# A change to a kernel

A Trainium2 kernel in raw Bass. Each change is traced through the code before it is run; then its result is given, and at the end why.

## The inputs

From the reference program:

~~~python
D_MODEL = 1024
BATCH = 1
SEQ = 1024
DEPTH = 1
DEC_BATCH = 8
DEC_SEQ = 8
PAST_LEN = 256
PAGE_SIZE = 128
POOL_WIDTH = D_MODEL // 4
SGU_WIDTH = D_MODEL // 4
ATT_WIDTH = D_MODEL // 2
MIX_WIDTH = POOL_WIDTH + SGU_WIDTH + ATT_WIDTH
POOL_WINDOWS = (2, 4, 8, 16)
POOL_GROUPS = len(POOL_WINDOWS)
POOL_GROUP_DIM = POOL_WIDTH // POOL_GROUPS
POOL_WMAX = max(POOL_WINDOWS)
POOL_BUF = POOL_WMAX - 1
SGU_GROUPS = 4
SGU_GROUP_DIM = SGU_WIDTH // SGU_GROUPS
SGU_CHUNK = 128
N_HEADS = 8
HEAD_DIM = ATT_WIDTH // N_HEADS
N_KV = 2
REP = N_HEADS // N_KV
N_BRANCH = 3
CMP_BLOCK = 32
CMP_HIDDEN = 2 * HEAD_DIM
SEL_BLOCK = 64
CMP_PER_SEL = SEL_BLOCK // CMP_BLOCK
N_SEL = 16
WINDOW = 512
Q_BLOCK = 128
FORCED_SCORE = 1e4
IN_WIDTH = POOL_WIDTH + 2 * SGU_WIDTH + ATT_WIDTH + N_BRANCH * 2 * N_KV * HEAD_DIM + N_HEADS * N_BRANCH
N_BUCKETS = 32
REL_MAX_DIST = 128
N_EXPERTS = 16
N_GROUPS = 4
EXPERTS_PER_GROUP = N_EXPERTS // N_GROUPS
TOP_K = 2
D_EXPERT = 512
LN_EPS = 1e-5
~~~

The reference program's inputs, by name, type and shape:

~~~text
x_prompt: float32 [1, 1024, 1024]
x_sample: float32 [8, 8, 1024]
cache_cmp_kv: float32 [1, 20, 128, 2, 2, 64]
cache_sel_kv: float32 [1, 20, 128, 2, 2, 64]
state_win_kv: float32 [1, 8, 256, 2, 2, 64]
state_pool: float32 [1, 8, 15, 256]
page_table: int32 [8, 2]
c_prompt: float32 [1, 1024]
c_sample: float32 [8, 1024]
w_in: float32 [1, 1024, 2072]
w_out: float32 [1, 1024, 1024]
pool_w: float32 [1, 4, 64, 64]
pool_scale: float32 [1, 256]
sgu_ln_g: float32 [1, 256]
sgu_ln_b: float32 [1, 256]
sgu_w: float32 [1, 4, 128, 128]
sgu_b: float32 [1, 4, 128]
cmp_pe: float32 [1, 2, 32, 64]
cmp_w1: float32 [1, 2, 2048, 128]
cmp_w2: float32 [1, 2, 128, 64]
rel_bias: float32 [32, 8]
w_mod: float32 [1, 1024, 6144]
b_mod: float32 [1, 6144]
ln_g: float32 [1, 2, 1024]
ln_b: float32 [1, 2, 1024]
router_w: float32 [1024, 16]
router_b: float32 [16]
moe_w_gate: float32 [1, 16, 1024, 512]
moe_w_up: float32 [1, 16, 1024, 512]
moe_w_down: float32 [1, 16, 512, 1024]
~~~

## The kernel

This version passes the check below. Parts that the changes do not touch are left out, as marked.

~~~python
import math
from contextlib import ExitStack
import numpy as np
import concourse.bass as bass
from concourse import mybir
F32, F32R, BF16, I32 = mybir.dt.float32, mybir.dt.float32r, mybir.dt.bfloat16, mybir.dt.int32
ALU, ACT, AX = mybir.AluOpType, mybir.ActivationFunctionType, mybir.AxisListType
P = 128
D = 1024
KT = D // P
SEQ, NB, JS = 1024, 8, 8
NS = NB * JS
NP_TILES = SEQ // P
NT = NP_TILES + 1
# ... lines 15 to 32 left out
NE, DE, MB = 16, 512, 128
# ... lines 34 to 59 left out
X1_ = L_ + 3 * PART
def keep_busy(c, pe, bank, count):
    for _ in range(count):
        pe.transpose(c.bank(bank)[:, 0:P], c.ident, c.ident)
def tile_rows(i):
    return P if i < NP_TILES else NS
def bucket(dist):
    n = np.maximum(dist, 0)
    half = NBUCK // 2
    nf = np.maximum(n, 1).astype(np.float32)
    large = half + (np.log(nf / np.float32(half)) / np.float32(math.log(128 / half)) * np.float32(NBUCK - half)).astype(np.int32)
    return np.where(n < half, n, np.minimum(large, NBUCK - 1))
def constants():
    c = {}
    r = np.arange(P)
    ident = np.eye(P)
    c["ident"] = ident
    dist = 1023 - np.arange(TABW)
    oh = np.zeros((NBUCK + 1, TABW))
    ok = dist >= 0
    oh[bucket(dist)[ok], np.arange(TABW)[ok]] = 1
    oh[NBUCK, ~ok] = 1
    c["onehot"] = oh
    tril = (r[:, None] <= r[None, :]).astype(float)
    s = np.arange(P) % NS
    blk = np.zeros((P, NS))
    blk[:NS] = (s[:NS, None] // JS == s[None, :NS] // JS)
    rep = np.zeros((P, NS))
    rep[:JS] = np.arange(JS)[:, None] == np.arange(NS)[None, :] % JS
    c["cph1"] = np.concatenate((tril, blk, rep), 1)
    share = np.zeros((P, 2, 16))
    for g, w in enumerate(WINDOWS):
        share[HD * (g % 2):HD * (g % 2) + HD, g // 2, :] = 1 / np.minimum(w, np.arange(16) + 1)
    c["share"] = share.reshape(P, 32)
    b4, rr, jj = r // 32, r % 32 // JS, r % JS
    selg = np.zeros((P, 2, P))
    for half in range(2):
        selg[(4 * half + b4) * JS + jj, half, r] = 1
    rowm = np.zeros((P, 2, NH, 3))
    for g in range(2):
        rowm[r, g, 4 * g + rr, :] = 1
    mine = np.zeros((P, 2, NB, JS))
    for half in range(2):
        mine[r, half, 4 * half + b4, :] = 1
    c["cph2"] = np.concatenate([a.reshape(P, -1) for a in (selg, rowm, mine, (1 - mine) * NEG)], 1)
    c["cph3"] = np.where(r[None, :] <= r[:, None], NEG, 0.0)
    strict = (r[:, None] < r[None, :]).astype(float)
    cols = [np.tile(NE - np.arange(NE), (P, 1)), np.tile(4 - np.arange(4), (P, 1)),
            np.tile(np.append(-1, MB * np.arange(1, 9)), (P, 1)), strict,
            np.tile(MB * (np.arange(NE)[:, None] > np.arange(NE)[None, :]).reshape(1, -1), (P, 1)),
            np.tile(r, (P, 1)), np.tile(P * np.arange(NT), (P, 1)), r[:, None]]
    c["cph4"] = np.concatenate(cols, 1)
    return {k: np.ascontiguousarray(v, np.float32) for k, v in c.items()}
CONST_SHAPES = {"ident": (P, P), "onehot": (NBUCK + 1, TABW), "cph1": (P, P + 2 * NS), "share": (P, 32),
                "cph2": (P, 2 * P + 48 + 4 * NS), "cph3": (P, P),
                "cph4": (P, NE + 4 + 9 + P + NE * NE + P + NT + 1)}
class Chip:
    pass
def allocate(c, drop, *tensors):
    for _ in range(drop):
        c.stacks.pop().close()
    c.stacks.append(ExitStack())
    return [c.stacks[-1].enter_context(c.nc.sbuf_tensor(name, [P, n], kind)) for name, n, kind in tensors]
def memory_mixer(c):
    c.h_hi, c.h_lo, c.b_parts, gap, c.l_parts = allocate(
        c, 0, ("h_hi", HALF_H, F32R), ("h_lo", HALF_H, F32R), ("b_parts", 2 * KT * 408, F32R),
        ("gap", KT * TOK - 2 * KT * 408, F32), ("l_parts", NH * D, F32R))
    c.low, = allocate(c, 1, ("low", L_, F32))
    c.high, = allocate(c, 0, ("high", ZR_ - L_, F32))
    c.top, = allocate(c, 0, ("top", END_ - ZR_, F32))
def memory_attention(c):
    c.score_parts, = allocate(c, 1, ("score_parts", 4 * SEQ + 2 * D, F32R))
def memory_output(c):
    c.wo_parts, c.mix_parts, c.high = allocate(
        c, 2, ("wo_parts", 2 * KT * D, F32R), ("mix_parts", 4 * D, F32R), ("high_2", 5 * D + P, F32))
def memory_routing(c):
    c.raw, c.work = allocate(c, 2, ("raw", 3 * PART, F32), ("work", 2 * D + 2 * DE, F32))
    c.w_hi, c.w_lo01 = allocate(c, 0, ("w_hi", 4 * PART, F32R), ("w_lo01", 2 * PART, F32R))
    c.scratch, c.scratch_16 = allocate(c, 0, ("scratch", 7168, F32), ("scratch_16", 4608, BF16))
def memory_experts(c):
# ... lines 140 to 146 stand in the diff
    c.keep = ctx.enter_context(nc.sbuf_tensor("keep", [P, KEEP], F32))
    c.psum = ctx.enter_context(nc.psum_tensor("psum", [P, 8 * 512], F32))
    c.sem = lambda name: ctx.enter_context(nc.semaphore(name))
    c.early = []
    def early_sem(name):
        c.early.append(nc.alloc_semaphore(name))
        return c.early[-1]
    c.early_sem = early_sem
    def view(off, *dims):
        n = 1
        for d in dims:
            n *= d
        at, home = (0, c.low) if off < L_ else (L_, c.high) if off < ZR_ else (ZR_, c.top)
        a = home[:, off - at:off - at + n]
        names = "abcd"[:len(dims)]
        if len(dims) == 1:
            return a
        lhs = " ".join(names)
        return a.rearrange(f"p ({lhs}) -> p {lhs}", **{k: d for k, d in zip(names, dims)})
    c.view = view
    c.bank = lambda b, n=512: c.psum[:, b * 512:b * 512 + n]
    keep = c.keep
    c.ident = keep[:, 0:P]
    c.gates = keep[:, P:P + 216].rearrange("p (a b) -> p a b", a=NT)
    c.xw = keep[:, P + 216:P + 234].rearrange("p (a b) -> p a b", a=NT)
    c.misc = keep[:, P + 234:KEEP]
    c.page = ctx.enter_context(nc.sbuf_tensor("page", [1, NB * NPAGE], I32))
    c.dest_i = ctx.enter_context(nc.sbuf_tensor("dest_i", [P, NT, 2], I32))
    c.dest_y = ctx.enter_context(nc.sbuf_tensor("dest_y", [P, NT, 2], I32))
    c.ids_i = ctx.enter_context(nc.sbuf_tensor("ids_i", [P, MAX_SLOTS + 1], I32))
    c.id_now = ctx.enter_context(nc.sbuf_tensor("id_now", [P, 1], I32))
    c.slot_e = ctx.enter_context(nc.sbuf_tensor("slot_e", [1, MAX_SLOTS], I32))
    c.start_e = ctx.enter_context(nc.sbuf_tensor("start_e", [1, NE + 1], I32))
    c.stacks = []
    memory_mixer(c)
    c.mod_d = nc.dram_tensor("mod_d", (9, 6 * D), F32).ap()
    c.tab_d = nc.dram_tensor("tab_d", (NH, TROWS, TABW), F32).ap()
    c.h2_d = nc.dram_tensor("h2_d", (TOK, D), F32).ap()
    c.y_d = nc.dram_tensor("y_d", ((MAX_SLOTS + 2) * MB, D), F32).ap()
    c.x1_d = nc.dram_tensor("x1_d", (TOK, D), F32).ap()
    c.mix = view(MIX_, KT, TOK)
    c.bias, c.bias_c = view(BIAS_, NH, NEAR), view(L_, NH, NC_P)
    c.qT = view(QT_, 4, TOK)
    c.k_raw, c.k_sample, c.k_first = view(KT_, 2, SEQ), view(KT_ + 2 * SEQ, 2, NS), view(K0_, 2, P)
    c.vs = view(VS_, NT, 2, 2, HD)
    c.modw = [view(W_ + 4 * D * n, 4, D) for n in range(4)] + [view(ZR_, 4, D)]
    c.modb = view(ZR_ + 4 * D, 6, MQ)
    c.cT = view(ZR_ + 4 * D + 6 * MQ, KT, 32)
    c.ln1_g = view(ZR_ + 4 * D + 7 * MQ, MQ)
    c.ln1_b = c.modb[:, 0, :]
    c.page_nat = [view(ZR_ + 512 * b, 2, 4, HD) for b in range(NB)]
    c.page_nat_in = [early_sem(f"page_nat_in{b}") for b in range(NB)]
    c.pe_n, c.pe_in = c.misc[:, 144:272], early_sem("pe_in")
    o = W_ + 2 * KT * 2 * 2 * (NC_P + NC_S * NB)
    c.cmp_w1 = view(o, 2, CB // 2, P)
    c.cmp_w2 = view(o + 4096, 2, HD)
    c.cmp_rows = [view(KVR_ + 512 * n, 2, 4, HD) for n in range(4)]
    c.cw_in = early_sem("cw_in")
    c.cmp_rows_in = [early_sem(f"cmp_rows_in{n}") for n in range(4)]
    c.modT = c.misc[:, 0:144].rearrange("p (a b) -> p a b", a=2 * KT)
    c.modw_in = [c.sem(f"modw_in{s}") for s in range(5)]
    c.modb_in, c.mod_half_done = c.sem("modb_in"), c.sem("mod_half_done")
    c.mods_ready, c.mods_out = c.sem("mods_ready"), c.sem("mods_out")
    c.fold_step, c.ln1_in = early_sem("fold_step"), early_sem("ln1_in")
    c.w_in_in = [early_sem(f"w_in_in{n}") for n in range(6)]
    c.out_done, c.cph_in = c.sem("out_done"), c.sem("cph_in")
    c.out_total = 0
    c.raw_in, c.lo_done, c.reloads = [[c.sem(f"raw_in{p}_{h}") for h in range(2)] for p in range(3)], [c.sem(f"lo_done{p}") for p in range(3)], c.sem("reloads")
    o = 0
    c.pool_w = view(S1_, 2, HD); o += 2 * HD
    c.pool_sc = view(S1_ + o, 2); o += 2
    c.sgu_wT = view(S1_ + o, 4, P); o += 4 * P
    c.sgu_wS = view(S1_ + o, 4, NS); o += 4 * NS
    c.sgu_b = view(S1_ + o, 2, P); o += 2 * P
    c.lnv_g = view(S1_ + o, PW)
    c.lnv_b = view(S1_ + o + PW, PW)
    c.p_last, c.p_new = c.lnv_g, c.lnv_b; o += 2 * PW
    c.pbuf = view(S1_ + o, PW); o += PW
    c.st = view(S1_ + o, 24); o += 24
    c.vn = [view(S1_ + o + PW * s, PW) for s in range(2)]
# ... lines 227 to 252 left out
def mod_vector(c, dve, v):
# ... lines 254 to 259 left out
    if v == 4:
# ... lines 261 to 263 left out
        shift, scale, offset = c.modb[:, 3, :], c.ln1_g, c.ln1_b
# ... lines 265 to 267 left out
        ins = dve.tensor_tensor(m, m, scale, ALU.mult)
    ins.then_inc(c.mods_ready, 1)
def mod_bias_load(c, pool, first, count):
    for q in range(4):
        src = bass.AP(tensor=c.t["b_mod"].tensor, offset=first * D + MQ * q, ap=[[0, 9], [D, count], [1, MQ]])
        pool.dma_start(c.modb[32 * q:32 * q + 9, first:first + count, :], src).then_inc(c.modb_in, 16)
# ... lines 274 to 301 left out
def weight_unit(c, u):
    for st, units in enumerate((A_UNITS, B_UNITS, C_UNITS)):
        n = u - FIRST_UNIT[st]
        if n < units:
            ks = slice(n * KT // units, (n + 1) * KT // units)
            return c.w_raw[st][:, ks, :], [a[:, ks, :] for a in c.w_parts[st]]
# ... lines 308 to 312 left out
def block_projection(c):
    nc, t, sem = c.nc, c.t, c.early_sem
    smp = NP_TILES
# ... lines 316 to 329 left out
    stats, mv, rstd = c.st[:, 0:6], c.st[:, 8:10], c.st[:, 12:13]
# ... lines 331 to 336 left out
    (xT_ready, hx_act, hx_dve, h_hi, h_lo, w_hi, w_lo, z_ready, z_act, z_dve, kT_ready, kT_evac, st_ready, sqrt_done,
     vn_ready, sg_ready, sg_evac, link) = (sem(n) for n in (
# ... lines 339 to 353 left out
    with nc.Block() as block:
        @block.sync
        def _(sp):
            w_src = t["w_in"][0].rearrange("(k p) n -> p k n", p=P)
            def load_x(i):
# ... lines 359 to 361 left out
                src = t["x_prompt"][0, i * P:(i + 1) * P, :] if i < smp else t["x_sample"].rearrange("b j d -> (b j) d")
# ... lines 363 to 432 left out
        def _(pool):
            def store_a(i):
                T, s = tile_rows(i), i % 2
                pool.wait_ge(z_act, i + 1)
                for name, br, at in (("cmp", 0, 0), ("sel", 1, 2 * P)):
                    if i < smp:
# ... lines 439 to 443 left out
            def store_b(i):
# ... lines 445 to 447 left out
                if i < smp:
# ... lines 449 to 452 left out
                if 4 <= i < smp:
# ... lines 454 to 457 left out
                if i == smp:
# ... lines 459 to 477 left out
            pool.dma_start(t["o_sgu_s"][0].rearrange("b j w -> (b j) w"), c.vn[smp % 2][0:NS, :]).then_inc(sgv_out, 16)
# ... lines 479 to 493 left out
        def _(pe):
# ... lines 495 to 540 left out
            def natural(n):
                st, i = n // NT, n % NT
# ... lines 543 to 545 left out
                hi, lo = c.w_parts[st]
                units = (A_UNITS, B_UNITS, C_UNITS)[st]
                for k in range(KT):
                    if n == 0 and k == 4:
                        transposes(1)
                    if st == 0 and k % 4 == 0:
                        pe.wait_ge(h_lo, 2 * i + 1 + k // 4)
                    if i == 0 and k * units % KT == 0:
                        pe.wait_ge(w_lo, FIRST_UNIT[st] + k * units // KT + 1)
                    for left, right in ((0, hi), (0, lo), (1, hi)):
                        mm = pe.matmul(stage_bank(n)[0:T, 0:WIDTHS[st]], h_parts[left][:, k, at:at + T], right[:, k, :],
                                       start=(k == 0 and left == 0 and right is hi), stop=(k == KT - 1 and left == 1))
                mm.then_inc(z_ready, 1)
            def keys(n):
                st, i = n // NT, n % NT
# ... lines 561 to 564 left out
                src = kv_b[i % 2] if st else kv_a[i % 2][:, 2 * P:]
                pe.transpose(c.bank(6)[:, 0:T], src[0:T, :], c.ident[0:T, 0:T]).then_inc(kT_ready, 1)
            def gating(i):
# ... lines 568 to 573 left out
                w = c.sgu_wT if i < smp else c.sgu_wS
# ... lines 575 to 639 left out
            for n in range(3 * NT):
                st, i = n // NT, n % NT
                natural(n)
                if st == 0 and i + 2 < NT:
# ... lines 644 to 646 left out
                if st == 2 and i >= 1:
# ... lines 648 to 650 left out
            for n in range(N_GROUPS_T):
                group(n)
                if n == 0:
                    gating(smp)
# ... lines 655 to 666 left out
        def _(act):
# ... lines 668 to 684 left out
            def h_part(i):
# ... lines 686 to 690 left out
                if i < smp:
                    for k in range(4):
                        a = act.activation(h[:, k, :], c.bank(2 * (i % 2))[:, k * P:(k + 1) * P], ACT.Identity,
                                           bias=c.modT[:, k, 0:1], scale=c.modT[:, KT + k, 0:1])
# ... lines 695 to 717 left out
            for n in range(2 * NT):
                st, i = n // NT, n % NT
# ... lines 720 to 722 left out
                if st == 0:
# ... lines 724 to 753 left out
            for n in range(N_GROUPS_T):
                if n >= 2:
                    for j, w in enumerate(CUTS):
# ... lines 757 to 761 left out
                        else:
                            act.activation(c.qT[:, n - 4, toks], piece_bank(pc)[:, 0:w], ACT.Identity, scale=SCALE)\
# ... lines 764 to 776 left out
        def _(dve):
            links = [0]
            def linked(ins):
                links[0] += 1
                ins.then_inc(link, 1)
                dve.wait_ge(link, links[0])
# ... lines 783 to 786 left out
            def h_values(i):
# ... lines 788 to 791 left out
                if i < smp:
# ... lines 793 to 797 left out
                for half in range(2):
# ... lines 799 to 801 left out
                    scale, shift = (c.modT[:, KT * v + 4 * half:KT * v + 4 * half + 4, 1:9].unsqueeze(3).to_broadcast([P, 4, NB, JS])
                                    for v in (1, 0))
                    linked(dve.tensor_tensor(dst, src, scale, ALU.mult))
# ... lines 805 to 812 left out
            def keys_out(n):
                st, i = n // NT, n % NT
                T = tile_rows(i)
                dve.wait_ge(kT_ready, n + 1)
                dst = c.k_first[:, st, :] if i == 0 else c.k_raw[:, st, i * P:i * P + T] if i < smp else c.k_sample[:, st, :]
                dve.tensor_copy(dst, c.bank(6)[:, 0:T]).then_inc(kT_evac, 1)
            def gated(i):
# ... lines 820 to 822 left out
                if i < smp:
# ... lines 824 to 916 left out
            for n in range(2 * NT):
                st, i = n // NT, n % NT
                if st == 0 and i + 2 < NT:
# ... lines 920 to 924 left out
                if st == 0 and 3 <= i < 3 + B_UNITS:
                    part_low(FIRST_UNIT[1] + i - 3)
                if st == 1 and i in (3, 4):
                    part_low(FIRST_UNIT[2] + i - 3)
                if st == 1 and i == 5:
# ... lines 930 to 942 left out
            for n in range(N_GROUPS_T):
                if n == 0:
                    mod_vector(c, dve, 5)
                    gated(smp)
# ... lines 947 to 1072 left out
def block_prompt_attention(c):
    nc, t, sem = c.nc, c.t, c.sem
# ... lines 1075 to 1112 left out
    (s_ps, s_ev, e_ev, t_ps, r_dve, r_act, v_ps, o_ev, cs_ev, ce_ev, cn_ev, cf_ev, wide, window_set, link, zero_set) = (
        sem(n) for n in ("ps_ps", "ps_ev", "pexp_ev", "pt_ps", "pr_dve", "pr_act", "pv_ps", "po_ev", "cs_ev", "ce_ev",
                         "cn_ev", "cf_ev", "cf_wide", "window_set", "p_link", "pc_zero"))
# ... lines 1116 to 1156 left out
    def key_groups(n):
        return [(br, 2 * (n - first) + m) for br, first in first_key_step.items() if first <= n < first + 2 for m in range(2)]
    out_step = place["sample", 5] + 6
    for n in range(N + 4):
# ... lines 1161 to 1172 left out
        if is_last_pair(n - 3):
            turn_number(("scale", prompt_at(n - 3) // 4), True)
# ... lines 1175 to 1194 left out
    with nc.Block() as block:
        @block.sync
        def _(sp):
# ... lines 1198 to 1209 left out
            first = (NE + 2) * MB
            sp.dma_start(c.y_d[first:].rearrange("(n p) d -> p n d", p=P),
                         c.view(BIAS_, D).unsqueeze(1).to_broadcast([P, MAX_SLOTS - NE, D])).then_inc(unused_out, 16)
            sp.dma_start(t["o_y_p"][0], row_broadcast(t["ln_b"], D, D, SEQ)).then_inc(filled, 16)
# ... lines 1214 to 1222 left out
        def _(pe):
# ... lines 1224 to 1336 left out
            def sample_out():
# ... lines 1338 to 1366 left out
            def scale_turn(b):
                what = ("scale", b)
# ... lines 1369 to 1374 left out
            for n in range(N + 4):
# ... lines 1376 to 1400 left out
                if n == out_step:
                    sample_out()
# ... lines 1403 to 1407 left out
        def _(pool):
# ... lines 1409 to 1417 left out
            for b in range(2 * NP_TILES):
                pool.wait_ge(cf_ev, b + 1)
                if b >= 2:
                    pool.wait_ge(t_ps, number["scale", b - 2] + 1)
                pool.tensor_copy(cf_wide[b % 2], cf[b % 2].unsqueeze(2).to_broadcast([P, NH, HD])).then_inc(wide, 1)
        @block.scalar
        def _(act):
            def exponentials(n):
# ... lines 1426 to 1434 left out
                for g in range(2):
                    act.wait_ge(s_ev, 2 * (first_piece[n + 1] - 1) + g + 1)
                    x = pb[n % 3][:, g, 0:w]
                    act.activation(x, x, ACT.Exp, bias=mx[:, at + g:at + g + 1], scale=-1.0, accum_out=sums[g]).then_inc(e_ev, 1)
            def key_high(part):
                br, half = part // 2, part % 2
# ... lines 1441 to 1476 left out
            for n in range(N + 5):
# ... lines 1478 to 1483 left out
                if is_last_pair(n - 4):
                    b = prompt_at(n - 4) // 4
                    what = ("scale", b)
# ... lines 1487 to 1506 left out
        def _(dve):
            links = [0]
            def linked(ins):
                links[0] += 1
                ins.then_inc(link, 1)
                dve.wait_ge(link, links[0])
# ... lines 1513 to 1557 left out
            def branch_result(b):
                i, br = TILE_ORDER[b // 2], b % 2
                dve.wait_ge(r_act, act_upto[number["scale", b] + 1])
# ... lines 1561 to 1633 left out
            def sample_out():
# ... lines 1635 to 1644 left out
            def key_low(part):
                br, half = part // 2, part % 2
                dve.wait_ge(k_hi_set, part + 1)
# ... lines 1648 to 1663 left out
            for n in range(N + 5):
# ... lines 1665 to 1693 left out
                if n == out_step:
                    sample_out()
# ... lines 1696 to 1707 left out
def block_output(c):
    nc, t, sem = c.nc, c.t, c.sem
    o = W_ + KT * D
    g1, scale2, shift2, lng, lnb, t0, t2_even, squares = (c.view(o + D * n, D) for n in range(8))
    t2 = [t2_even, c.view(W_, D)]
    scale2s, shift2s = (c.view(L_ + D * n, D) for n in (0, 1))
    st = c.view(o + 8 * D, 24)
    g1s = squares
# ... lines 1716 to 1725 left out
    total, less, less32, var, rstd, eps = (st[:, 4 * n:4 * n + 1] for n in range(6))
# ... lines 1727 to 1729 left out
    (o_ps, o_ev, mean_ready, var_ready, x1_ready, h2_ready, t_ps, t_ev, r_ps, r_ev, link) = (
        sem(n) for n in ("oo_ps", "oo_ev", "o_mean", "o_var", "x1_ready", "h2_ready", "ot_ps", "ot_ev", "r_ps", "r_ev", "o_link"))
    wo_hi, wo_lo, mix_hi, mix_lo, squared, eps_set = (sem(n) for n in ("wo_hi", "wo_lo", "mix_hi", "mix_lo", "o_squared", "o_eps"))
    p_ev, s_ps, pick_set = sem("o_parts"), sem("o_sums"), sem("o_pick")
    smp = NP_TILES
    tiles = (smp,) + tuple(range(smp))
    with nc.Block() as block:
        @block.sync
        def _(sp):
# ... lines 1739 to 1741 left out
            def load_x(s):
                i = tiles[s]
                T = tile_rows(i)
                src = t["x_prompt"][0, i * P:(i + 1) * P, :] if i < smp else t["x_sample"].rearrange("b j d -> (b j) d")
# ... lines 1746 to 1768 left out
        def _(pe):
            def project(s, first):
                i = tiles[s]
                if first == 0:
# ... lines 1773 to 1776 left out
                    if i < smp:
                        pe.wait_ge(mix_lo, i + 1)
                for k in range(first, first + 4):
                    if i == 0:
                        pe.wait_ge(wo_lo, k + 1)
                    for n in range(2):
                        if i == smp:
# ... lines 1784 to 1790 left out
                if first:
# ... lines 1792 to 1830 left out
        def _(act):
# ... lines 1832 to 1849 left out
            def variance(s):
                T = tile_rows(tiles[s])
                act.wait_ge(mean_ready, s + 1)
                act.activation(squares[0:T, :], t0[0:T, :], ACT.Square, bias=less32[0:T, :], scale=1.0 / 32,
                               accum_out=var[0:T, :]).then_inc(squared, 1)
                act.wait_ge(squared, s + 1)
                act.activation(var[0:T, :], var[0:T, :], ACT.Sqrt, bias=eps[0:T, :]).then_inc(var_ready, 1)
            high_parts(0)
            act.wait_ge(eps_set, 1)
# ... lines 1859 to 1862 left out
            for s in range(NT + 2):
# ... lines 1864 to 1869 left out
                if 2 <= s + 1 < smp:
                    high_parts(s + 1)
            act.activation(squares[0:1, 0:1], eps[0:1, :], ACT.Sigmoid)
        @block.vector
        def _(dve):
            links = [0]
            def linked(ins):
                links[0] += 1
                ins.then_inc(link, 1)
                dve.wait_ge(link, links[0])
            dve.memset(c.logits, 0.0)
            dve.memset(eps, EPS).then_inc(eps_set, 1)
# ... lines 1882 to 1885 left out
            def residual(s):
                i = tiles[s]
                T = tile_rows(i)
                if i == smp:
# ... lines 1890 to 1894 left out
                if i < smp:
# ... lines 1896 to 1905 left out
            def normed(s):
# ... lines 1907 to 1910 left out
                dve.wait_ge(var_ready, s + 1)
# ... lines 1912 to 1916 left out
                linked(dve.scalar_tensor_tensor(out=out, in0=t0[0:T, :], scalar=less[0:T, :],
                                                in1=(scale2 if i < smp else scale2s)[0:T, :], op0=ALU.add, op1=ALU.mult))
                dve.scalar_tensor_tensor(out=out, in0=out, scalar=rstd[0:T, :], in1=(shift2 if i < smp else shift2s)[0:T, :],
# ... lines 1920 to 1941 left out
            for s in range(NT + 2):
# ... lines 1943 to 1948 left out
                if 2 <= s + 1 < smp:
                    low_parts(s + 1)
            dve.wait_ge(r_ev, NT)
def block_routing(c):
    nc, t, sem = c.nc, c.t, c.sem
# ... lines 1954 to 1963 left out
    strict, before, place_n, tile_at, row = new(P), new(NE, NE), new(P), new(NT), new(1)
# ... lines 1965 to 1991 left out
    sg, cnt_ready, cnt_ps, before_ps, dest_ready, ids_ps, tab_ready, link, picked, chosen, place_set, first_ps, first_id, consts_in = (
        sem(n) for n in ("sig_ready", "cnt_ready", "cnt_ps", "before_ps", "dest_ready", "ids_ps", "tab_ready", "r_link",
                         "picked", "chosen", "place_set", "first_ps", "first_id", "consts_in"))
# ... lines 1995 to 1997 left out
    with nc.Block() as block:
# ... lines 1999 to 2013 left out
        def _(pool):
# ... lines 2015 to 2017 left out
            for n, width in enumerate((8, 4, 2, 1)):
                pool.wait_ge(picked, n + 1)
                out = mine[:, :, 0:width] if width > 1 else c.xw.rearrange("p i k -> p k i").unsqueeze(3)
# ... lines 2021 to 2028 left out
        def _(dve):
            links = [0]
            def linked(ins):
                links[0] += 1
                ins.then_inc(link, 1)
                dve.wait_ge(link, links[0])
# ... lines 2035 to 2169 left out
def block_experts(c):
    nc, t, sem = c.nc, c.t, c.sem
# ... lines 2172 to 2176 left out
        sem(n) for n in ("x8_ps", "x8_hi", "x8_lo", "gate8_done", "up8_done", "silu8", "a_ready",
                         "a_hi", "a_lo", "y_act", "y_second", "y_out"))
# ... lines 2179 to 2187 left out
    def expert_loop(eng, first, slot, split):
# ... lines 2189 to 2203 left out
        first()
# ... lines 2205 to 2209 left out
    with nc.Block() as block:
# ... lines 2211 to 2285 left out
        def _(act):
# ... lines 2287 to 2296 left out
                    ins = act.copy(xT[0][:, 512 * h:512 * h + 512], c.bank(4 + h))
                ins.then_inc(x_hi, 1)
            def aT_part(s):
                act.wait_ge(a_ps, s + 1)
                act.wait_ge(a_hi, s + 1)
                act.copy(aT[0], c.bank(6)).then_inc(a_hi, 1)
            def y_part(s):
                act.wait_ge(down_done, s + 1)
                act.wait_ge(y_out, s * 16 + 16)
                act.copy(y[:, 0:512], c.bank(2)).then_inc(y_act, 1)
                act.copy(y[:, 512:], c.bank(3)).then_inc(y_second, 1)
                act.wait_ge(y_act, s + 1)
                act.wait_ge(y_second, s + 1)
                act.dma_start(c.y_d[bass.ds(s * MB, MB), :], y).then_inc(y_out, 16)
            def slot(s, among):
                act.wait_ge(gate_done, s + 1)
                act.wait_ge(a_ready, s + 1)
                act.activation(sg, c.bank(0), ACT.Silu).then_inc(sil, 1)
                aT_part(s)
                among(0)
                act.wait_ge(up_done, s + 1)
                x_part(s + 1)
                among(1)
                y_part(s)
                among(2)
            act.sem_inc(y_out, 16)
            act.sem_inc(a_hi, 1)
            def first():
                x_part(0)
                for h in range(2):
                    act.wait_ge(c.raw_in[2][h], 16)
                    at = PART * 2 + h * PART // 2
                    act.copy(c.w_hi[:, at:at + PART // 2], c.raw[:, at:at + PART // 2]).then_inc(hi_done[2], 1)
            expert_loop(act, first, slot, split)
            n = slots(act)
            aT_part(n)
            y_part(n)
            act.wait_ge(y_out, n * 16 + 32)
            act.sem_inc(fetches, 1)
        @block.vector
        def _(dve):
            def split(p, e, odd, begun, halves=range(2)):
                for h in halves:
                    dve.wait_ge(hi_done[p], e * 2 + 1 + h)
                    o, at = PART * p + h * PART // 2, place(p, odd) + h * PART // 2
                    low = c.w_lo01[:, at:at + PART // 2] if p < 2 else c.w_lo2[:, at - 2 * PART:at - 2 * PART + PART // 2]
                    dve.tensor_tensor(low, c.raw[:, o:o + PART // 2],
                                      c.w_hi[:, at:at + PART // 2].bitcast(F32), ALU.subtract).then_inc(c.lo_done[p], 1)
            def x_part(s):
                dve.wait_ge(x_hi, s + 1)
                for h in range(2):
                    cols = slice(512 * h, 512 * h + 512)
                    ins = dve.tensor_tensor(xT[1][:, cols], c.bank(4 + h), xT[0][:, cols].bitcast(F32), ALU.subtract)
                ins.then_inc(x_lo, 1)
            def aT_part(s):
                dve.wait_ge(a_hi, s + 2)
                dve.wait_ge(a_lo, s + 1)
                dve.tensor_tensor(aT[1], c.bank(6), aT[0].bitcast(F32), ALU.subtract).then_inc(a_lo, 1)
            def first():
                split(0, 0, 0, None, (1,))
                x_part(0)
                split(1, 0, 0, None)
                split(2, 0, 0, None)
            def slot(s, among):
                aT_part(s)
                among(0)
                dve.wait_ge(sil, s + 1)
                dve.wait_ge(up_done, s + 1)
                dve.tensor_tensor(a, c.bank(1), sg, ALU.mult).then_inc(a_ready, 1)
                x_part(s + 1)
                among(1)
                among(2)
            dve.sem_inc(a_ready, 1)
            dve.sem_inc(a_lo, 1)
            expert_loop(dve, first, slot, split)
            aT_part(slots(dve))
def block_combine(c):
    nc, t, sem = c.nc, c.t, c.sem
    RY = NT
    def part(n, count=1):
# ... lines 2377 to 2397 stand in the diff
        @block.tensor
        def _(pe):
            for i in range(ON_DVE, NT):
                T = tile_rows(i)
                pe.wait_ge(d_done, i + 1 - ON_DVE)
                pe.wait_ge(y_in[i % RY], 32 * (i // RY + 1))
                if i >= 4 + ON_DVE:
                    pe.wait_ge(g2_done, i - 3)
                for n in range(2):
                    for k in range(2):
                        mm = pe.matmul(c.bank(2 * (i % 4) + n)[0:T, :], diag[0:T, i, k, 0:T],
                                       yy[i % RY][k][0:T, 512 * n:512 * n + 512], start=(k == 0), stop=(k == 1))
                mm.then_inc(y_sum, 1)
        @block.gpsimd
        def _(pool):
            def fetch(i):
                T = tile_rows(i)
                for k in range(2):
                    pool.indirect_dma_start(yy[i % RY][k][0:T, :], None, c.y_d,
                                            bass.IndirectOffsetOnAxis(ap=c.dest_y[0:T, i, k:k + 1], axis=0)).then_inc(y_in[i % RY], 16)
            for i in range(RY):
# ... lines 2419 to 2425 stand in the diff
            for i in range(ON_DVE, NT):
                T = tile_rows(i)
# ... lines 2428 to 2437 stand in the diff
                act.wait_ge(sum_ready, i + 1)
                act.activation(q[:, 8:9], q[:, 0:1], ACT.Identity, scale=-1.0 / (32 * D)).then_inc(less_done, 1)
                act.activation(q[:, 4:5], q[:, 0:1], ACT.Identity, scale=-1.0 / D).then_inc(less_done, 1)
                act.wait_ge(less_done, 2 * i + 1)
                act.activation(squares[0:T, :], acc[i % 2][0:T, :], ACT.Square, bias=q[:, 8:9], scale=1.0 / 32,
                               accum_out=q[:, 12:13]).then_inc(squared, 1)
                act.wait_ge(squared, i + 1)
                act.activation(q[:, 12:13], q[:, 12:13], ACT.Sqrt, bias=eps[0:T, :]).then_inc(var_ready, 1)
                if i >= 1:
                    scale(i - 1)
        @block.vector
        def _(dve):
            links = [0]
            def linked(ins):
                links[0] += 1
                ins.then_inc(link, 1)
                dve.wait_ge(link, links[0])
            def residual(i):
                T = tile_rows(i)
# ... lines 2457 to 2464 stand in the diff
                    dve.wait_ge(y_sum, i + 1 - ON_DVE)
                    total = c.psum[0:T, D * (i % 4):D * (i % 4) + D]
                dve.tensor_tensor(ac, total, (g2 if i < smp else g2s)[0:T, :], ALU.mult).then_inc(g2_done, 1)
                dve.wait_ge(g2_done, i + 1)
                dve.wait_ge(c.x1_in[i], 32)
                q = st[0:T, 24 * (i % 2):24 * (i % 2) + 24]
                dve.scalar_tensor_tensor(out=ac, in0=x1[0:T, i, :], scalar=ALPHA, in1=ac, op0=ALU.mult, op1=ALU.add,
                                         accum_out=q[:, 0:1]).then_inc(sum_ready, 1)
# ... lines 2473 to 2481 stand in the diff
                dve.wait_ge(var_ready, i + 1)
                if i < smp:
                    if i >= 2:
                        dve.wait_ge(scaled, i - 1)
                    dve.reciprocal(q[:, 16:17], q[:, 12:13]).then_inc(n_ready, 1)
                    return
                linked(dve.reciprocal(q[:, 16:17], q[:, 12:13]))
                dve.scalar_tensor_tensor(out=out, in0=out, scalar=q[:, 16:17], in1=lnb2[0:T, :],
                                         op0=ALU.mult, op1=ALU.add).then_inc(b_done, 1)
            dve.memset(eps, EPS).then_inc(eps_set, 1)
            linked(dve.tensor_tensor(both, c.xw[:, :, 0], c.xw[:, :, 1], ALU.add))
            linked(dve.reciprocal(both, both))
            dve.tensor_tensor(c.xw, c.xw, both.unsqueeze(2).to_broadcast([P, NT, 2]), ALU.mult).then_inc(shares, 1)
            dve.wait_ge(shares, 1)
            dve.wait_ge(c.v_in, 64)
            for i in range(NT):
                residual(i)
                if i >= 1:
                    normed(i - 1)
            normed(smp)
        @block.sync
# ... lines 2503 to 2513 stand in the diff
INPUTS = ("x_prompt", "x_sample", "cache_cmp_kv", "cache_sel_kv", "state_win_kv", "state_pool", "page_table",
          "c_prompt", "c_sample", "w_in", "w_out", "pool_w", "pool_scale", "sgu_ln_g", "sgu_ln_b", "sgu_w", "sgu_b",
          "cmp_pe", "cmp_w1", "cmp_w2", "rel_bias", "w_mod", "b_mod", "ln_g", "ln_b", "router_w", "router_b",
          "moe_w_gate", "moe_w_up", "moe_w_down")
OUTPUTS = (("o_y_p", (1, SEQ, D)), ("o_y_s", (NB, JS, D)),
           ("o_cmp_p", (1, 1, SEQ, 2, NKV, HD)), ("o_cmp_s", (1, NB, JS, 2, NKV, HD)),
           ("o_sel_p", (1, 1, SEQ, 2, NKV, HD)), ("o_sel_s", (1, NB, JS, 2, NKV, HD)),
           ("o_win_p", (1, 1, 512, 2, NKV, HD)), ("o_win_s", (1, NB, PAST, 2, NKV, HD)),
           ("o_pool_p", (1, 1, PBUF, PW)), ("o_pool_s", (1, NB, PBUF, PW)), ("o_sgu_s", (1, NB, JS, PW)))
def build_program(nc, t):
    with ExitStack() as ctx:
        c = setup(nc, ctx, t)
        for part in BLOCKS:
            part(c)
        while c.stacks:
            c.stacks.pop().close()
def kernel(**inputs):
    import concourse.bacc as bacc
    from concourse.bass_utils import run_bass_kernel_spmd
    nc = bacc.Bacc("TRN2", target_bir_lowering=False, num_devices=1)
    arrays, t = {}, {}
    made = constants()
    for name in INPUTS + CONST_INPUTS:
        a = np.ascontiguousarray(made[name] if name in made else inputs[name])
        arrays[f"in_{name}"] = a
        t[name] = nc.dram_tensor(f"in_{name}", a.shape, mybir.dt.from_np(a.dtype), kind="ExternalInput").ap()
    for name, shape in OUTPUTS:
        t[name] = nc.dram_tensor(f"out_{name}", shape, F32, kind="ExternalOutput").ap()
    build_program(nc, t)
    r = run_bass_kernel_spmd(nc, [arrays], core_ids=[0])
    return tuple(r.results[0][f"out_{name}"] for name, _ in OUTPUTS)
~~~

## The check

Each version is built for the chip and then run in the instruction-level simulator with its race detector on. The run must end, and the outputs must be finite and agree with the reference within bounds. A version can fail by a data race, a semaphore race, a deadlock, NaN or inf, wrong values, a read of memory that it has not written, or a refusal by the build. The simulator fills memory that was never written with NaN and refuses most reads of bytes that still belong to an earlier tile. The race detector takes semaphore waits and drains, with what follows from them, as order. Queue order serves between TensorE's matmuls and transposes, except in the row-tile case below; on another engine it does not order a compute instruction's write after an earlier compute instruction's read, whatever the distance. It also counts as data races, when nothing orders them, two engines on one PSUM bank and 32-partition quadrant, reads included; two matmuls from different row tiles of one tiling mode into one bank and quadrant; and two Pool instructions in which different Q7 cores both read or both write the same 16 partitions, the cores being counted from each operand's start partition. A wait on an engine's compute instruction covers its earlier compute instructions. Most reads of SBUF or PSUM bytes last written under another tensor's name are refused, padding included.

## Change 1, to the kernel above

~~~diff
--- before.py
+++ after.py
@@ -140,7 +140,7 @@
     c.w_lo2, c.x_parts, c.a_parts = allocate(
         c, 1, ("w_lo2", 2 * PART, F32R), ("x_parts", 2 * D, F32R), ("a_parts", 2 * DE, F32R))
 def memory_combine(c):
-    c.combine, = allocate(c, 2, ("combine", 2 * NT * D + 7 * D + 64 + NT * 2 * P, F32))
+    c.combine, = allocate(c, 2, ("combine", 2 * NT * D + 10 * D + 64 + NT * 2 * P, F32))
 def setup(nc, ctx, t):
     c = Chip()
     c.nc, c.t = nc, t
@@ -2377,21 +2377,23 @@
         return c.combine[:, D * n:D * (n + count)]
     yy = [[part(2 * s + k) for k in range(2)] for s in range(RY)]
     acc = [part(2 * RY + s) for s in range(2)]
-    nrm = [part(2 * RY + 2 + s) for s in range(3)]
-    g2s = part(2 * RY + 5)
+    NN = 6
+    nrm = [part(2 * RY + 2 + s) for s in range(NN)]
+    g2s = part(2 * RY + 2 + NN)
     x1 = c.raw[:, 0:NT * D].rearrange("p (i d) -> p i d", i=NT)
     lng2, lnb2, g2 = (c.raw[:, D * (NT + n):D * (NT + n + 1)] for n in range(3))
-    o = (2 * RY + 6) * D
-    squares = part(2 * RY + 6)
+    o = (2 * RY + 3 + NN) * D
+    squares = part(2 * RY + 3 + NN)
     o += D
     st, eps, both = c.combine[:, o:o + 48], c.combine[:, o + 48:o + 49], c.combine[:, o + 49:o + 49 + NT]
     shares = sem("y9_shares")
     diag = c.combine[:, o + 64:o + 64 + NT * 2 * P].rearrange("p (i k q) -> p i k q", i=NT, k=2)
-    n_ready, scaled, sample_out = sem("n9_ready"), sem("n9_scaled"), sem("y9_sample")
+    n_ready, scaled, once_out = sem("n9_ready"), sem("n9_scaled"), sem("y9_once")
     y_in = [sem(f"y9_in{s}") for s in range(RY)]
-    done = [sem(f"y9_out{s}") for s in range(3)]
-    b_done, d_done, y_sum, g2_done, sum_ready, less_done, squared, var_ready, eps_set, link = (
-        sem(n) for n in ("b9_done", "d9_done", "y9_sum", "g29_done", "m9_ready", "less9_done", "s9_squared", "v9_ready", "e9_set", "l9"))
+    reused = NT - NN
+    done = [sem(f"y9_out{s}") for s in range(reused)]
+    b_done, d_done, y_sum, g2_done, sum_ready, less_done, squared, var_ready, eps_set, link, half_sum = (
+        sem(n) for n in ("b9_done", "d9_done", "y9_sum", "g29_done", "m9_ready", "less9_done", "s9_squared", "v9_ready", "e9_set", "l9", "h9_sum"))
     smp = NP_TILES
     ON_DVE = 2
     with nc.Block() as block:
@@ -2419,7 +2421,8 @@
                 fetch(i)
             for i in range(smp):
                 pool.wait_ge(scaled, i + 1)
-                pool.dma_start(t["o_y_p"][0, i * P:(i + 1) * P, :], nrm[i % 3], accum_op=ALU.add).then_inc(done[i % 3], 16)
+                pool.dma_start(t["o_y_p"][0, i * P:(i + 1) * P, :], nrm[i % NN],
+                               accum_op=ALU.add).then_inc(done[i] if i < reused else once_out, 16)
         @block.scalar
         def _(act):
             act.wait_ge(shares, 1)
@@ -2428,10 +2431,12 @@
                 for k in range(2):
                     a = act.activation(diag[0:T, i, k, :], c.ident[0:T, :], ACT.Identity, scale=c.xw[0:T, i, k:k + 1])
                 a.then_inc(d_done, 1)
+            act.wait_ge(y_in[1], 32)
+            act.activation(yy[1][0], yy[1][0], ACT.Identity, scale=c.xw[:, 1, 0:1]).then_inc(half_sum, 1)
             act.wait_ge(eps_set, 1)
             def scale(i):
                 act.wait_ge(n_ready, i + 1)
-                act.activation(nrm[i % 3], nrm[i % 3], ACT.Identity, scale=st[:, 24 * (i % 2) + 16:24 * (i % 2) + 17]).then_inc(scaled, 1)
+                act.activation(nrm[i % NN], nrm[i % NN], ACT.Identity, scale=st[:, 24 * (i % 2) + 16:24 * (i % 2) + 17]).then_inc(scaled, 1)
             for i in range(NT):
                 T = tile_rows(i)
                 q = st[0:T, 24 * (i % 2):24 * (i % 2) + 24]
@@ -2457,8 +2462,12 @@
                 ac = acc[i % 2][0:T, :]
                 if i < ON_DVE:
                     dve.wait_ge(y_in[i], 32)
-                    linked(dve.tensor_scalar(ac, yy[i][0][0:T, :], c.xw[0:T, i, 0:1], None, ALU.mult))
-                    linked(dve.scalar_tensor_tensor(out=ac, in0=yy[i][1][0:T, :], scalar=c.xw[0:T, i, 1:2], in1=ac,
+                    first = yy[i][0][0:T, :]
+                    if i == 0:
+                        linked(dve.tensor_scalar(first, first, c.xw[0:T, i, 0:1], None, ALU.mult))
+                    else:
+                        dve.wait_ge(half_sum, 1)
+                    linked(dve.scalar_tensor_tensor(out=ac, in0=yy[i][1][0:T, :], scalar=c.xw[0:T, i, 1:2], in1=first,
                                                     op0=ALU.mult, op1=ALU.add))
                     total = ac
                 else:
@@ -2473,9 +2482,9 @@
             def normed(i):
                 T = tile_rows(i)
                 q = st[0:T, 24 * (i % 2):24 * (i % 2) + 24]
-                out = nrm[i % 3][0:T, :]
-                if i >= 3:
-                    dve.wait_ge(done[i % 3], 16 * (i // 3))
+                out = nrm[i % NN][0:T, :]
+                if i >= NN:
+                    dve.wait_ge(done[i - NN], 16)
                 dve.wait_ge(less_done, 2 * i + 2)
                 linked(dve.scalar_tensor_tensor(out=out, in0=acc[i % 2][0:T, :], scalar=q[:, 4:5], in1=lng2[0:T, :],
                                                 op0=ALU.add, op1=ALU.mult))
@@ -2503,11 +2512,11 @@
         def _(sp):
             sp.dma_start(g2s[0:NS, :], sample_rows(c, 5)).then_inc(c.v_in, 16)
             sp.wait_ge(b_done, 1)
-            sp.dma_start(t["o_y_s"].rearrange("b j d -> (b j) d"), nrm[smp % 3][0:NS, :]).then_inc(sample_out, 16)
+            sp.dma_start(t["o_y_s"].rearrange("b j d -> (b j) d"), nrm[smp % NN][0:NS, :]).then_inc(once_out, 16)
             sp.wait_ge(c.out_done, c.out_total)
-            for s in range(3):
-                sp.wait_ge(done[s], 16 * ((smp - s + 2) // 3))
-            sp.wait_ge(sample_out, 16)
+            for s in range(reused):
+                sp.wait_ge(done[s], 16)
+            sp.wait_ge(once_out, 16 * (smp - reused + 1))
 BLOCKS = (block_projection, retire_early_semaphores, memory_attention, block_prompt_attention, memory_output, block_output, memory_routing, block_routing,
           memory_experts, block_experts, memory_combine, block_combine)
 CONST_INPUTS = ("ident", "onehot", "cph1", "share", "cph2", "cph3", "cph4")
~~~

### Trace

1. The diff in order.
 - `memory_combine`: the `combine` tensor grows from `+ 7 * D` to `+ 10 * D`.
 - Views: `NN = 6` slots in `nrm`; `g2s`, `o`, `squares` move. `sample_out` becomes `once_out`, `done` keeps `reused = NT - NN` entries, `half_sum` is added.
 - Pool: output DMA from `nrm[i % NN]`, signalling `done[i]` or `once_out`.
 - ScalarE: new wait on `y_in[1]` and an in-place activation on `yy[1][0]`; `scale` uses `% NN`.
 - VectorE `residual`: tile 0 scales `yy[0][0]` in place; tile 1 waits on `half_sum`.
 - VectorE `normed`: slot modulus and the reuse wait change.
 - Sync: sample store slot, its semaphore and the final waits change.

2. Does the layout fit the tensor? NT = 9 and RY = 9. `yy` holds parts 0 to 17, `acc` 18 and 19, `nrm` 20 to 25, `g2s` = part(26), `squares` = part(27). Then `o = (18 + 3 + 6) * D`, plus D, is 28 * D. The tensor has 18 * D + 10 * D = 28 * D before the 64 columns of `st`, `eps`, `both` and the 2304 of `diag`. The end is 28672 + 64 + 2304 = 31040, exactly the allocation, and no views overlap.

3. Does it fit SBUF? 31040 floats are 124160 bytes. `allocate(c, 2, ...)` drops the `w_lo2` and `w_hi` groups. `c.raw` holds `x1` (9 D) plus three D vectors, which agrees with PART = 4096. The dropped groups held 6 * 4096 + 2 * 4096 + 2048 + 1024 = 35840 floats, or 143360 bytes. The new tensor takes less than what the expert phase already held at the same stack height, so space closes with about 19 KB to spare against that phase.

4. Semaphore count: `done` had 3 entries and still has 3; `sample_out` is replaced one for one; `half_sum` is one more. The Trainium skill gives 256 per core. Many declarations are left out, so the total cannot be formed; nothing printed shows the limit being reached.

5. Output slots by hand. Prompt tiles 0 to 5 use slots 0 to 5 for the first time and need no wait. Tile 6 uses slot 0: `dve.wait_ge(done[i - NN], 16)` is `done[0]`, raised by the DMA of tile 0. Tile 7 uses slot 1 and waits for `done[1]`. Tile 8, the sample, uses slot 2 and waits for `done[2]`. Each of these semaphores gets exactly one DMA's 16, the full count, so the read of the slot has finished. That DMA was issued after `pool.wait_ge(scaled, i + 1)`, so ScalarE's in-place scale is ordered too.

6. The old reuse waits for tiles 3 to 5 are gone. What else rested on them? The column `q[:, 16:17]` of `st` alternates by parity and is read by `scale(i)`. For prompt tiles from 2 on, `dve.wait_ge(scaled, i - 1)` puts the rewrite after `scale(i - 2)`; for tile 4 this asks for scaled 3, the scale of tile 2. That closes for tiles 2 to 7.

7. Tile 8 takes the sample branch, which has no `scaled` wait before `linked(dve.reciprocal(q[:, 16:17], ...))`. Can `scale(6)` still be reading that column? The old wait on `done[2]` at 32 counted only the stores of tiles 2 and 5, so it was not the guard. ScalarE's loop issues in trip 7 the Sqrt of tile 7 and then `scale(6)`; trip 8 issues the Sqrt of tile 8 with `var_ready` 9. `dve.wait_ge(var_ready, i + 1)` waits for 9, and a wait on an engine's compute instruction covers its earlier compute instructions, `scale(6)` included. Closed.

8. The other `st` columns and `acc` by parity: `residual(i)` comes after `normed(i - 2)` on VectorE. That one waited for `less_done` 2(i - 2) + 2 and `var_ready` i - 1, so ScalarE's reads of columns 0 and 8 and of `acc` for tile i - 2 are over. ScalarE's rewrite of columns 4, 8 and 12 waits for `sum_ready` i + 1, which covers VectorE's earlier reads. None of these used `done`.

9. Tile 0 in `residual`: `y_in[0]` at 32 means both gathers landed in full. `linked(dve.tensor_scalar(first, first, ...))` waits for its completion before `scalar_tensor_tensor` reads `first`. The result goes to `acc[0]`, also linked before the following multiply by g2. An elementwise in-place operation at identical addresses reads no shifted element.

10. Tile 1: is the weight ready, and is the in-place product ordered? ScalarE passed `act.wait_ge(shares, 1)`, so the normalised `c.xw` is visible. It waits for `y_in[1]` at 32, both DMAs' total, and writes `yy[1][0]`. VectorE waits for `y_in[1]` and for `half_sum` 1, attached to that activation, before reading `yy[1][0]` and `yy[1][1]`. RY = NT means no later fetch rewrites it, and TensorE starts at tile 2. T is 128, so the whole-partition operand was fully gathered. SBUF float32 with a [P, 1] scale is a form ScalarE takes. The value is w0*y0 + w1*y1, the same as before.

11. Can the new waits form a cycle? ScalarE issues all `d_done` work first, then waits for `y_in[1]`. Pool issues all nine fetches before its first `scaled` wait, so `y_in[1]` arrives. VectorE's `shares` and `eps_set` precede `residual(0)`. `residual(1)` waits for `half_sum`, which needs nothing from `residual(0)`. `normed(6)` needs `done[0]`, hence scaled 1, issued by ScalarE in trip 1 after `n_ready` 1 from `normed(0)`. No cycle.

12. `once_out`: tiles 3 to 7 give five DMAs and the sample store one, 6 * 16 = 96. The only wait is `16 * (smp - reused + 1)` = 16 * 6 = 96, reached only by the whole set. The skill page on DMA warns about partial waits on a shared semaphore; there is none here. Increments come from both Pool and SP queues, on which the Trainium skill states no ban. Sync waits for `done[0..2]` at 16 each as well, so all nine stores are covered.

13. The sample store reads `nrm[smp % NN]`, slot 2, after `b_done` 1 from the last VectorE write there. `g2s` is filled by DMA with `c.v_in`, and VectorE waits for 64 before the loop. New slots 3 to 5 are written by `normed` for all 128 rows before `scale` reads them.

14. No fault is found. The riskiest new access is ScalarE's in-place scaling of `yy[1][0]` beside VectorE, closed by `dve.wait_ge(half_sum, 1)`; next is the reuse of slots 0 to 2, closed by `done[i - NN]`. What remains open is the unseen semaphore total. The forecast is that the version passes.

Verdict before the run: it passes the check (chance of passing: 89 in 100).

### Result

The version failed with a semaphore race.

~~~text
SemaphoreRace: SP (I-11237) increments semaphore 231:y9_once from 80 to 96 and is not ordered after Pool (I-11256)'s wait for it >= 80, which can be met by Pool (I-11007) (incremented it to 16), Pool (I-11009) (incremented it to 32), Pool (I-11011) (incremented it to 48), Pool (I-11013) (incremented it to 64), Pool (I-11015) (incremented it to 80) and also by Pool (I-11009) (incremented it to 32), Pool (I-11011) (incremented it to 48), Pool (I-11013) (incremented it to 64), Pool (I-11015) (incremented it to 80) and this update: on hardware the wait may pass after either.
~~~

## Trying a fix

The message names Pool's wait, I-11256, for `y9_once` at 80 or more, and SP's update, I-11237, from 80 to 96. No printed line writes that wait; it likely belongs to the end of the block, where Pool awaits its own DMAs. Change 1 gives `once_out` five Pool stores, tiles 3 to 7, or 80, and one SP store. `b_done` orders SP's store after VectorE's last write, but not after those five completions. SP's 16 can therefore stand in for a missing Pool 16. Step 12 counted only SP's wait for 96. A repair must keep other engines' increments out of Pool's count. Issuing the sample store from Pool does that without another semaphore. The three `done` entries already have Pool alone as producer.

~~~diff
--- before.py
+++ after.py
@@ -2424,4 +2424,6 @@
                 pool.dma_start(t["o_y_p"][0, i * P:(i + 1) * P, :], nrm[i % NN],
                                accum_op=ALU.add).then_inc(done[i] if i < reused else once_out, 16)
+            pool.wait_ge(b_done, 1)
+            pool.dma_start(t["o_y_s"].rearrange("b j d -> (b j) d"), nrm[smp % NN][0:NS, :]).then_inc(once_out, 16)
         @block.scalar
         def _(act):
@@ -2512,6 +2514,4 @@
         def _(sp):
             sp.dma_start(g2s[0:NS, :], sample_rows(c, 5)).then_inc(c.v_in, 16)
-            sp.wait_ge(b_done, 1)
-            sp.dma_start(t["o_y_s"].rearrange("b j d -> (b j) d"), nrm[smp % NN][0:NS, :]).then_inc(once_out, 16)
             sp.wait_ge(c.out_done, c.out_total)
             for s in range(reused):
~~~

All six updates of `once_out` now come from Pool, so its closing count should become 96, equal to SP's printed wait. Pool waits for `b_done` before reading slot 2, after all prompt stores are issued; VectorE needs only the earlier `done[2]`, so no cycle arises. Semaphore and space totals are unchanged. The remaining risk is a second fault hidden by this one, or a closing wait that behaves otherwise than supposed. Chance of passing: 88 in 100.

The patched version passed the check.

The run confirms that the race is gone once all updates of `once_out` come from Pool; the patched version was not run on a chip. Where Pool's wait comes from remains a guess: `block_combine` is printed in full and does not write it. "VectorE needs only the earlier `done[2]`" is too narrow: `done[0]` and `done[1]` are awaited too, without a cycle. The sample store gives up SP's queue and follows the prompt stores.

## Why change 1 failed

An increment that a `>=` wait did not count, and that can stand in for a counted one, must be ordered after the wait or after the counted increments; the message reports neither. Before the change, `done` belonged to Pool and `sample_out` to sync.

On a chip, Pool's wait could pass with one of its stores unfinished. Sync's wait for 96 needs all six, though, and no printed line uses the outputs after Pool's wait. Harm is therefore unlikely; no chip run shows it (not run).

The trace in hindsight. Step 12 went wrong. It noticed that "Increments come from both Pool and SP queues", then closed on "The only wait is `16 * (smp - reused + 1)`" and on the absence of a ban. It assumed that the printed waits were all the waits. Step 14, which left only the semaphore total open, rests on the same assumption.

The printed code gave a warning: the change merged Pool's signals with sync's own `sample_out`. Asking whether a wait for Pool's own total, 5 * 16 = 80, could be met by another mix gives 4 * 16 + 16 at once. Each issuing queue's subtotal needed the check as well as the grand total.

On a recount, the layout of step 2, the slot reuse of step 5, the `st` column of step 7 and `half_sum` in step 10 hold.

To carry over. When a change lets DMAs issued by two engines share one completion semaphore, check each engine's own subtotal as a possible wait value as well as the grand total: if a wait for that value exists, printed or not, another mix of increments reaches it, and the foreign increment is ordered neither after the wait nor after the increments that it counts, this checker can report a semaphore race, as it did here.
